# A change to a kernel

A Trainium2 kernel in raw Bass. Each change is traced through the code before it is run; then its result is given, and at the end why.

## The inputs

From the reference program:

~~~python
D_MODEL = 1024
BATCH = 1
SEQ = 256
DEPTH = 1
DEC_BATCH = 1
DEC_SEQ = 32
PAST_LEN = 512
CHUNK = 64
MIX_WIDTH = D_MODEL
GLA_HEADS = 4
GLA_VALUE_WIDTH = MIX_WIDTH // 2
GLA_KEY_WIDTH = GLA_VALUE_WIDTH // 2
GLA_HEAD_K = GLA_KEY_WIDTH // GLA_HEADS
GLA_HEAD_V = GLA_VALUE_WIDTH // GLA_HEADS
GLA_LOW_RANK = 16
GLA_GATE_NORMALIZER = 16.0
FOX_WIDTH = MIX_WIDTH - GLA_VALUE_WIDTH
FOX_HEAD_DIM = 64
FOX_HEADS = FOX_WIDTH // FOX_HEAD_DIM
FOX_Q_BLOCK = 128
IN_WIDTH = 2 * GLA_KEY_WIDTH + 2 * GLA_VALUE_WIDTH + GLA_LOW_RANK + 3 * FOX_WIDTH + FOX_HEADS
N_EXPERTS = 64
N_GROUPS = 8
TOPK_GROUPS = 4
TOP_K = 8
D_EXPERT = 256
D_SHARED = 256
ROUTED_SCALE = 2.5
EXPERT_BLOCK = 256
NORM_EPS = 1e-6
kernel_name = 'gla_fox_moe_adaln_stream_step'
_drawn_inputs = setup_inputs
def setup_inputs(seed: int = 0) -> dict:
    key = jax.random.key(seed)
    ks = jax.random.split(key, 32)
    def nrm(k, shape, s):
        return jax.random.normal(k, shape, jnp.float32) * s
    nl, d = DEPTH, D_MODEL
    return {
        'x_prompt': nrm(ks[0], (BATCH, SEQ, d), 1.0),
        'x_sample': nrm(ks[1], (DEC_BATCH, DEC_SEQ, d), 1.0),
        'state_gla': nrm(ks[2], (nl, DEC_BATCH, GLA_HEADS, GLA_HEAD_K, GLA_HEAD_V), 1.0),
        'cache_fox_k': nrm(ks[3], (nl, DEC_BATCH, PAST_LEN, FOX_HEADS, FOX_HEAD_DIM), 1.0),
        'cache_fox_v': nrm(ks[4], (nl, DEC_BATCH, PAST_LEN, FOX_HEADS, FOX_HEAD_DIM), 1.0),
        'cache_fox_logf': jax.nn.log_sigmoid(3.0 + nrm(ks[5], (nl, DEC_BATCH, PAST_LEN, FOX_HEADS), 1.0)),
        'c_prompt': nrm(ks[6], (BATCH, d), 1.0),
        'c_sample': nrm(ks[7], (DEC_BATCH, d), 1.0),
        'w_ada': nrm(ks[8], (nl, d, 6 * d), 0.5 * d ** -0.5),
        'b_ada': nrm(ks[9], (nl, 6 * d), 0.02),
        'g_norm_mix': 1.0 + nrm(ks[10], (nl, d), 0.05),
        'g_norm_ffn': 1.0 + nrm(ks[11], (nl, d), 0.05),
        'w_in': nrm(ks[12], (nl, d, IN_WIDTH), d ** -0.5),
        'w_gla_gk2': nrm(ks[13], (nl, GLA_LOW_RANK, GLA_KEY_WIDTH), GLA_LOW_RANK ** -0.5),
        'b_gla_gk': nrm(ks[14], (nl, GLA_KEY_WIDTH), 0.02),
        'g_gla_out': 1.0 + nrm(ks[15], (nl, GLA_HEAD_V), 0.05),
        'b_fox_f': jax.random.uniform(ks[16], (nl, FOX_HEADS), jnp.float32, 1.0, 5.0),
        'g_fox_out': 1.0 + nrm(ks[17], (nl, FOX_WIDTH), 0.05),
        'w_out': nrm(ks[18], (nl, MIX_WIDTH, d), MIX_WIDTH ** -0.5),
        'w_router': nrm(ks[19], (nl, d, N_EXPERTS), d ** -0.5),
        'b_router': nrm(ks[20], (nl, N_EXPERTS), 0.01),
        'w_exp_gate': nrm(ks[21], (nl, N_EXPERTS, d, D_EXPERT), d ** -0.5),
        'w_exp_up': nrm(ks[22], (nl, N_EXPERTS, d, D_EXPERT), d ** -0.5),
        'w_exp_down': nrm(ks[23], (nl, N_EXPERTS, D_EXPERT, d), D_EXPERT ** -0.5),
        'w_sh_gate': nrm(ks[24], (nl, d, D_SHARED), d ** -0.5),
        'w_sh_up': nrm(ks[25], (nl, d, D_SHARED), d ** -0.5),
        'w_sh_down': nrm(ks[26], (nl, D_SHARED, d), D_SHARED ** -0.5),
        'g_final': 1.0 + nrm(ks[27], (d,), 0.05),
    }
def setup_inputs(seed=0):
    import zlib
    import numpy as np
    out = dict(_drawn_inputs(seed))
    spreads = {}
    factors = {'cache_fox_logf': 2.96, 'b_gla_gk': 4.904, 'g_gla_out': 2.952, 'g_fox_out': 3.51}
    for name, (base, spread) in spreads.items():
        noise = np.random.default_rng([zlib.crc32(name.encode()), seed]).standard_normal(out[name].shape)
        drawn = base * np.exp(spread * noise) if base else spread * noise
        out[name] = jnp.asarray(drawn.astype(out[name].dtype))
    for name, factor in factors.items():
        out[name] = (out[name] * factor).astype(out[name].dtype)
    return out
~~~

## The kernel

This version passes the check below. Parts that the changes do not touch are left out, as marked.

~~~python
from contextlib import ExitStack
import concourse.bass as bass
from concourse import mybir
ALU = mybir.AluOpType
ACT = mybir.ActivationFunctionType
AX = mybir.AxisListType.X
F32 = mybir.dt.float32
BF16 = mybir.dt.bfloat16
F32R = mybir.dt.float32r
I32 = mybir.dt.int32
P = 128
D = 1024
KC = D // P
NP_, NS_ = 256, 32
N = NP_ + NS_
TN = [128, 128, 32]
T0 = [0, 128, 256]
PAST = 512
GH, GK, GV = 4, 64, 128
FH, FD = 8, 64
LR = 16
E, DE = 64, 256
NG, TOPG, TOPK = 8, 4, 8
RSCALE = 2.5
EPS = 1e-6
NEG = -1e30
BLK = 64
CAP = 64
MAXB = -(-N // CAP)
PAIRS = E // 2
C_GQ, C_GK, C_GV, C_GG, C_LR, C_FQ, C_FK, C_FV, C_FF = 0, 256, 512, 1024, 1536, 1552, 2064, 2576, 3088
SLOT = 2048
def layer(nc, x_prompt, x_sample, state_gla, cache_fox_k, cache_fox_v, cache_fox_logf, c_prompt, c_sample,
          w_ada, b_ada, g_norm_mix, g_norm_ffn, w_in, w_gla_gk2, b_gla_gk, g_gla_out, b_fox_f, g_fox_out,
          w_out, w_router, b_router, w_exp_gate, w_exp_up, w_exp_down, w_sh_gate, w_sh_up, w_sh_down, g_final,
          y_prompt, y_sample, st_prompt, st_sample, k_prompt, v_prompt, f_prompt, k_sample, v_sample, f_sample):
    ctx = ExitStack()
    place = {"at": nc.sbuf_base + (-nc.sbuf_base) % 64}
    def sb_at(name, shape, dt, at):
        return nc.alloc_sbuf_tensor_at(name, shape, dt, offset=at)
    def sb(name, shape, dt=F32):
        size = 2 if dt == BF16 else 4
        for s in shape[1:]:
            size *= s
        at = place["at"]
        place["at"] = at + size + (-size) % 64
        return sb_at(name, shape, dt, at)
    ident = sb("ident", [P, P])
    ones = sb("ones", [P, P])
    upper = sb("upper", [P, P])
    lower = sb("lower", [P, P])
    before = sb("before", [P, P])
    glamask = sb("glamask", [P, BLK])
    identb = sb("identb", [P, P], BF16)
    causal = sb("causal", [P, P], BF16)
    epst = sb("epst", [P, 1])
    g_mix = sb("g_mix", [P, KC])
    g_ffn = sb("g_ffn", [P, KC])
    g_fin = sb("g_fin", [P, KC])
    b_adaT = sb("b_adaT", [P, 6, KC])
    adaT = sb("adaT", [P, 6, 2, KC])
    gain1 = sb("gain1", [P, 2, KC])
    gain2 = sb("gain2", [P, 2, KC])
    g_gla = sb("g_gla", [P, 1])
    g_fox = sb("g_fox", [P, 4])
    b_gk = sb("b_gk", [P, 2])
    b_ff = sb("b_ff", [P, FH])
    b_rt = sb("b_rt", [P, E])
    w_gk2 = sb("w_gk2", [LR, 256])
    w_rt = sb("w_rt", [P, KC, E])
    w_lf = sb("w_lf", [P, KC, LR + FH])
    cT = sb("cT", [P, 2, KC])
    scT = sb("scT", [P, KC, 2])
    xT = sb("xT", [P, KC, N])
    rstdB = sb("rstdB", [P, N])
    hT = sb("hT", [P, KC, N])
    base = place["at"]
    RING = base
    NSLOT = 12
    FRONT = 6
    ring = [sb_at(f"ring{i}", [P, SLOT], F32, RING + 8192 * i) for i in range(NSLOT)]
    pair = [sb_at(f"pair{i}", [P, 2 * SLOT], F32, RING + 16384 * i) for i in range(FRONT // 2)]
    place["at"] = RING + 8192 * FRONT
    gqk = sb("gqk", [P, 4, N])
    zt = sb("zt", [P, 16, N])
    o_tok = sb_at("o_tok", [P, 3, D], F32, place["at"] - 4 * 16 * N)
    prob = [sb_at(f"prob{i}", [P, PAST + NS_], F32, place["at"] - 4 * 16 * N + 12288 + 2176 * i) for i in range(2)]
    whi = [sb_at(f"whi{i}", [P, KC, 256], F32R, place["at"] + 8192 * i) for i in range(2)]
    wlo = [sb_at("wlo0", [P, KC, 256], F32R, place["at"] + 16384)]
    toks = sb("toks", [P, 4, 3, 512])
    sq1 = sb_at("sq1", [P, KC, N], F32, place["at"])
    qA = sb("qA", [FD + 2, FH, N])
    kA = sb("kA", [FD + 2, FH, N])
    x_tok = sb_at("x_tok", [P, 3, D], F32, place["at"])
    wlo.append(sb_at("wlo1", [P, KC, 256], F32R, place["at"]))
    hhi = sb_at("hhi", [P, KC, N], F32R, place["at"] + 8192)
    hlo = sb_at("hlo", [P, KC, N], F32R, place["at"] + 8192 + 4 * KC * N)
    kS = sb("kS", [FD + 2, FH, PAST])
    cacheK = sb("cacheK", [P, 4, 512])
    probT = [sb_at(f"probT{i}", [P, 256], F32, place["at"] - 8192 + 1024 * i) for i in range(2)]
    cacheV = sb("cacheV", [P, 4, 512])
    sq = sb_at("sq", [P, KC, N], F32, place["at"])
    xn = sb_at("xn", [P, KC, N], F32, place["at"] + 9216)
    g_t = sb("g_t", [P, 2, N])
    kl_tok = sb_at("kl_tok", [P, 3, 256], F32, place["at"])
    g_a = sb("g_a", [P, 2, N])
    g_b = sb("g_b", [P, 2, N])
    junk = sb_at("junk", [P, 512], F32, place["at"])
    g_c = sb("g_c", [P, 2, N])
    sqsum1 = sb_at("sqsum1", [P, N], F32, place["at"])
    qe = sb("qe", [P, 2, N])
    ke = sb("ke", [P, 2, N])
    qb = sb("qb", [P, 2, N])
    kl = sb("kl", [P, 2, N])
    a_t = sb("a_t", [P, 2, 3, 2, BLK])
    states = sb("states", [P, 6, 2, GV])
    dec = sb("dec", [P, 2, 5])
    logf = sb("logf", [P, 3, FH])
    lf_t = sb("lf_t", [P, 3, FH])
    lf_m = sb("lf_m", [P, 3, FH])
    pastf = sb("pastf", [P, 4, FH])
    crow = sb("crow", [FH, 2, N])
    srow = sb("srow", [FH, PAST])
    glr = sb("glr", [LR, N])
    nmax = sb("nmax", [P, 24])
    rsum = sb("rsum", [P, 24])
    rinv = sb("rinv", [P, 24])
    ssq5 = sb("ssq5", [P, 3, 5])
    rs5 = sb("rs5", [P, 3, 5])
    mT = hT
    ada_row = sb("ada_row", [P, 512])
    assert place["at"] <= nc.sbuf_usable_end, (place["at"], nc.sbuf_usable_end)
    place["at"] = RING + 8192 * NSLOT
    acc = sb("acc", [P, KC, N])
    h2T = sb("h2T", [P, KC, N])
    actT = sb("actT", [P, 2, N])
    scoreT = sb_at("scoreT", [E, N], F32, place["at"])
    sil = sb("sil", [P, 2, N])
    sc = sb("sc", [P, 3, E])
    ch = sb("ch", [P, 3, E])
    top = sb("top", [P, 3 * NG, 8])
    gs = sb("gs", [P, 3, NG])
    t8 = sb("t8", [P, 3, 8])
    r_a = sb("r_a", [P, 3 * E])
    r_b = sb("r_b", [P, 3 * E])
    r_c = sb("r_c", [P, 3 * E])
    r_n = sb("r_n", [P, 3])
    restart = {w: sb(f"restart{w}", [P, 3 * w]) for w in (NG, E)}
    wrt = sb("wrt", [P, 3, E])
    posm = sb("posm", [P, 3, E + 2])
    w_hl = sb("w_hl", [P, 3, 2, E + 2], F32R)
    iota = sb("iota", [P, MAXB * CAP])
    iota_i = sb("iota_i", [P, MAXB * CAP], I32)
    mcount = sb("mcount", [1, PAIRS])
    nx = sb("nx", [1, PAIRS])
    nxc = sb("nxc", [1, PAIRS])
    table = sb("table", [1, 2 * PAIRS + E + 2], I32)
    rank_at = sb("rank_at", [E, E])
    rank_i = sb("rank_i", [E, E], I32)
    tie_i = sb("tie_i", [E, E + 1], I32)
    tie = sb("tie", [E, E + 1])
    e_col = sb("e_col", [E, 1])
    key = sb("key", [E, E + 1])
    rank = sb("rank", [E, 1])
    c_col = sb("c_col", [E, 1])
    onehot = sb("onehot", [E, E])
    h2hl = sb("h2hl", [P, 5, KC, P], F32R)
    yT = h2T
    yout = sb_at("yout", [P, 3, D], F32, place["at"] - 4 * 5 * D)
    sq2 = sb_at("sq2", [P, KC, N], F32, place["at"] - 4 * 3 * D)
    sel = sb("sel", [P, 3, 2, CAP], F32R)
    wp = sb("wp", [P, 3, 2, 2], F32R)
    comb = sb("comb", [P, N], F32R)
    ws = sb("ws", [P, 1])
    xs = sb("xs", [P, KC, P])
    xg = sb("xg", [P, KC, P])
    silg = sb("silg", [P, DE])
    hid = sb("hid", [P, DE])
    hidT = sb("hidT", [P, 2, P])
    yhi = sb("yhi", [P, D], F32R)
    ylo = sb("ylo", [P, D], F32R)
    sqsum2 = sb("sqsum2", [P, N])
    rstdT = sb("rstdT", [P, 3])
    assert place["at"] <= nc.sbuf_usable_end, (place["at"], nc.sbuf_usable_end)
    expert_w = [sb_at(f"expert_w{i}", [P, 3, SLOT], F32, RING + 3 * 8192 * i) for i in range(4)]
    psum = nc.alloc_psum_tensor("psum", [P, 8 * 512], F32)
    bank = [psum[:, 512 * i:512 * i + 512] for i in range(8)]
    crow_d = nc.dram_tensor("crow_d", [2, FH, N], F32, kind="Internal").ap()
    srow_d = nc.dram_tensor("srow_d", [FH, PAST], F32, kind="Internal").ap()
    def sem(name):
        return ctx.enter_context(nc.semaphore(name))
    s = {n: sem(n) for n in (
        "x_in c_in small_in cache_in state_in consts zeros xT_ps xT_ok sq_ok ssq_ps rstd_ok rinv_ok xn_ok sc_ok gains_in row_zeros ada_row ada_T ada_ok "
        "gain_ok hhi_act hhi_dve hT_act hT_dve hlo_ok whi_ok wlo_ok lf_zero lr_ps z_ps z_act z_dve narrow_ps glr_ok ff_ok lf_abs lf_ln logf_ok f_out crow_ps crow_ok crow_out rows_in ones_ok "
        "tok_ps tok_act tok_dve kv_out cK_ps cK_act cK_dve gate_ps gate_x gate_abs gate_ln cum_ok gexp_ok gprod_ok klT_ps klT_ok aT_ps aT_ok "
        "upd_ps state_ok st_out go_ps go_ok sc_ps max_ok exp_ok pT_ps pT_ok po_ps po_ok ssq_act rs_act on_ok mT_ps mT_act mT_dve "
        "mix_ps x1_ok d_chain a_chain w_used x2_sq h2n_ok h2_ok h2s_ok rt_ps rt_sc rtT_ps wrt_ok gu_ps sil_ok act_ok "
        "dn_ps acc_ok h2t_ps h2hi_ok h2lo_ok pos_ps rank_ok order_ps table_ok iota_ok rt_zeros sel_ok slots_ps ws_ok comb_ok xs_ps xs_ok xg_ps xg_ok pgu_ps sl_ok hid_ok hidT_ps hidT_ok yd_ps yhi_ok ylo_ok comb_ps fin_ok sqsum_ok y_act y_dve ssqT_ps rstdT_ok y_ok y_ok_dve out_done").split()}
    ring_in = [sem(f"ring_in{i}") for i in range(NSLOT)]
    wa = w_ada[0].rearrange("(p k) n -> p k n", k=KC)
    wi = w_in[0].rearrange("(p k) n -> p k n", k=KC)
    wo = w_out[0].rearrange("(j p) n -> p j n", p=P)
    GROUPS = [C_GQ, C_GV, C_GG, C_FQ, C_FK, C_FV]
    pieces = []
    for k in range(KC):
        pieces.append((wa[:, k, 0:2048], 1))
    for c in GROUPS:
        pieces.append((wi[:, :, c:c + 512], 2))
    for r in (1, 2):
        for k in range(KC):
            pieces.append((wa[:, k, 2048 * r:2048 * r + 2048], 1))
    for j in range(0, 8, 4):
        pieces.append((wo[:, j:j + 4, :], 2))
    at, slots_of, loads, owner, waits_of, turn = 0, [], [0] * NSLOT, {}, [], []
    for n, (_, w) in enumerate(pieces):
        assert w == 1 or at % 2 == 0
        sl = [(at + i) % FRONT for i in range(w)]
        at += w
        waits_of.append(max([owner[q] for q in sl if q in owner], default=-1))
        for q in sl:
            owner[q] = n
        slots_of.append(sl)
        loads[sl[0]] += 1
        turn.append(loads[sl[0]])
    FIRST_WIN, FIRST_R1, FIRST_WO = KC, KC + 6, KC + 6 + 2 * KC
    def half_group(g):
        return pair[slots_of[FIRST_WIN + g // 2][0] // 2][:, :].rearrange("p (k n) -> p k n", k=KC)[:, :, 256 * (g % 2):256 * (g % 2) + 256]
    def piece_in(eng, n):
        eng.wait_ge(ring_in[slots_of[n][0]], 16 * turn[n])
    def piece(n):
        return ring[slots_of[n][0]] if pieces[n][1] == 1 else pair[slots_of[n][0] // 2]
    SHARED = FRONT
    for q in range(3):
        loads[SHARED + q] += 1
    EARLY = 4
    SPREAD = 6
    assert (E - EARLY) % (2 * SPREAD) == 0
    FIRST_KEY = (N + 1) * E
    block = ctx.enter_context(nc.Block())
    small = [
        (g_mix[:, :], g_norm_mix[0].rearrange("(p k) -> p k", k=KC)),
        (g_ffn[:, :], g_norm_ffn[0].rearrange("(p k) -> p k", k=KC)),
        (g_fin[:, :], g_final.rearrange("(p k) -> p k", k=KC)),
        (b_adaT[:, :, :], b_ada[0].rearrange("(m p k) -> p m k", m=6, k=KC)),
        (g_gla[:, :], g_gla_out[0].rearrange("(p o) -> p o", o=1)),
        (g_fox[:, :], g_fox_out[0].rearrange("(j p) -> p j", p=P)),
        (b_gk[:, :], b_gla_gk[0].rearrange("(j p) -> p j", p=P)),
        (b_ff[:, :], b_fox_f[0].partition_broadcast(P)),
        (b_rt[:, :], b_router[0].partition_broadcast(P)),
        (w_gk2[:, :], w_gla_gk2[0]),
        (w_rt[:, :, :], w_router[0].rearrange("(p k) n -> p k n", k=KC)),
        (w_lf[:, :, 0:LR], wi[:, :, C_LR:C_LR + LR]),
        (w_lf[:, :, LR:], wi[:, :, C_FF:C_FF + FH]),
    ]
    SMALL = 16 * (len(small) - 4)
    NKEY = (128, 256, PAST + NS_)
    def score(u):
        b = 4 + 2 * (u % 2)
        return psum[:, 512 * b:512 * b + 1024]
    def divide(dve, i, link):
        n = TN[i]
        dve.wait_ge(s["po_ps"], 8 * i + 8)
        link(dve.reciprocal(rinv[0:n, 8 * i:8 * i + 8], rsum[0:n, 8 * i:8 * i + 8]))
        dve.tensor_tensor(o_tok[0:n, i, 512:1024].rearrange("t (h d) -> t h d", h=FH),
                          bank[2 + i % 2][0:n, :].rearrange("t (h d) -> t h d", h=FH),
                          rinv[0:n, 8 * i:8 * i + 8].unsqueeze(2).broadcast_to([n, FH, FD]), ALU.mult).then_inc(s["po_ok"], 1)
    def num(eng, v):
        return v if isinstance(v, int) else eng.snap(v)
    def pair_blocks(eng, b):
        b = num(eng, b)
        further = eng.value_load(table[0:1, bass.ds(b, 1)], min_val=0, max_val=MAXB - 1)
        first = eng.value_load(table[0:1, bass.ds(num(eng, b + PAIRS), 1)], min_val=0, max_val=PAIRS * MAXB - 1)
        return further, first
    def expert_at(eng, at, largest):
        return eng.value_load(table[0:1, bass.ds(num(eng, at + 2 * PAIRS), 1)], min_val=0, max_val=largest)
    def each_block(eng, b, body):
        further, first = pair_blocks(eng, b)
        with eng.If(further > 0):
            with eng.Fori(0, further) as j:
                body(eng.snap(first + j), j, False)
        body(eng.snap(first + further), further, True)
    def total_blocks(eng):
        further, first = pair_blocks(eng, PAIRS - 1)
        return eng.snap(first + further + 1)
    def update(b, c):
        w = 2 * (b // 2) % 4 + c
        return bank[2 if b == 4 else b % 2][:, GV * w:GV * w + GV]
    def inter(i, q):
        if i == 2:
            return bank[q][:, 0:256]
        return bank[6 + q][:, 256 * i:256 * i + 256]
    def y_half(y, i, q):
        return y[0:TN[i], i, :].rearrange("t (p k) -> t k p", k=KC)[:, 4 * q:4 * q + 4, :]
    def silu_gate(i):
        return toks[0:TN[i], 1, i, :]
    @block.sync
    def _(sp):
        for i, (src, tn) in enumerate(((x_prompt[0, 0:128], 128), (x_prompt[0, 128:256], 128), (x_sample[0], 32))):
            sp.dma_start(x_tok[0:tn, i, :], src).then_inc(s["x_in"], 16)
        for n, (src, w) in enumerate(pieces):
            if waits_of[n] >= 0:
                m = waits_of[n]
                if FIRST_WIN <= m < FIRST_R1:
                    sp.wait_ge(s["wlo_ok"], 2 * (m - FIRST_WIN) + 2)
                else:
                    sp.wait_ge(s["w_used"], m + 1 if m < FIRST_WIN else m + 1 - len(GROUPS))
            dst = piece(n)[:, :]
            if w == 2:
                dst = dst.rearrange("p (k n) -> p k n", n=src.shape[2])
            sp.dma_start(dst, src).then_inc(ring_in[slots_of[n][0]], 16)
        sp.wait_ge(s["x1_ok"], KC)
        sp.wait_ge(s["kv_out"], 96)
        sp.wait_ge(s["st_out"], 64)
        sp.wait_ge(s["f_out"], 32)
        for q, w, k in ((0, w_sh_gate, KC), (1, w_sh_up, KC), (2, w_sh_down, 2)):
            sp.dma_start(ring[SHARED + q][:, :], w[0].rearrange("(p k) n -> p (k n)", k=k)).then_inc(ring_in[SHARED + q], 16)
        GATE_UP, DOWN = ((0, w_exp_gate, KC), (1, w_exp_up, KC)), ((2, w_exp_down, 2),)
        def expert(u, e, parts):
            for q, w, k in parts:
                src = w[0].rearrange("e (p k) n -> e p (k n)", k=k)[bass.ds(e, 1)].rearrange("e p n -> (e p) n")
                sp.dma_start(expert_w[u][:, q, :], src).then_inc(ring_in[3 * u + q], 16)
        for u in range(4):
            sp.wait_ge(s["mix_ps"], KC)
            if u == 2:
                sp.wait_ge(s["dn_ps"], KC)
            expert(u, u, GATE_UP + DOWN)
        sp.wait_ge(s["table_ok"], 1)
        with sp.Fori(1, PAIRS // 2) as it:
            for u in range(2):
                further, first = pair_blocks(sp, it * 2 + (u - 2))
                done = sp.snap(first + further + 1)
                ab = [expert_at(sp, it * 4 + (2 * u + x), E - 1) for x in range(2)]
                sp.wait_ge(s["pgu_ps"], done)
                for x in range(2):
                    expert(2 * u + x, ab[x], GATE_UP)
                sp.wait_ge(s["yd_ps"], done)
                for x in range(2):
                    expert(2 * u + x, ab[x], DOWN)
    @block.scalar
    def _(act):
        act.dma_start(cT[:, 0, :], c_prompt[0].rearrange("(p k) -> p k", k=KC)).then_inc(s["c_in"], 16)
        act.dma_start(cT[:, 1, :], c_sample[0].rearrange("(p k) -> p k", k=KC)).then_inc(s["c_in"], 16)
        act.wait_ge(s["c_in"], 32)
        act.activation(scT[:, :, :].rearrange("p k g -> p g k"), cT[:, :, :], ACT.Silu).then_inc(s["sc_ok"], 1)
        with nc.allow_non_contiguous_dma(reason="vectors of a few hundred elements"):
            for dst, src in small[:4]:
                act.dma_start(dst, src).then_inc(s["gains_in"], 16)
        for k in range(KC):
            act.wait_ge(s["xT_ok"], k + 1)
            act.activation(sq[:, k, :], xT[:, k, :], ACT.Square).then_inc(s["sq_ok"], 1)
        act.wait_ge(s["consts"], 1)
        act.wait_ge(s["ssq_ps"], 1)
        act.activation(rstdB[:, :], bank[6][:, 0:N], ACT.Sqrt, bias=epst[:, 0:1], scale=1.0 / D).then_inc(s["rstd_ok"], 1)
        with nc.allow_non_contiguous_dma(reason="vectors of a few hundred elements"):
            for dst, src in small[4:]:
                act.dma_start(dst, src).then_inc(s["small_in"], 16)
        act.dma_start(pastf[:, :, :], cache_fox_logf[0, 0].rearrange("(j p) h -> p j h", p=P)).then_inc(s["cache_in"], 16)
        for c in range(2):
            act.dma_start(states[:, 4, c, :], state_gla[0, 0, 2 * c:2 * c + 2].rearrange("h k v -> (h k) v")).then_inc(s["state_in"], 16)
        def ada_rows(r, b):
            act.wait_ge(s["w_used"], KC * (r + 1))
            act.wait_ge(s["row_zeros"], 1)
            if r:
                act.wait_ge(s["ada_T"], r)
            for j in range(4):
                act.copy(ada_row[32 * j:32 * j + 2, :], bank[b][32 * j:32 * j + 2, :]).then_inc(s["ada_row"], 1)
        ada_rows(0, 5)
        def split_hi(g):
            piece_in(act, FIRST_WIN + g // 2)
            if g >= 2:
                act.wait_ge(s["z_ps"], 2 * g - 2)
            act.copy(whi[g % 2][:, :, :], half_group(g)).then_inc(s["whi_ok"], 1)
        split_hi(0)
        act.wait_ge(s["gain_ok"], 2)
        act.wait_ge(s["xn_ok"], 1)
        for out, done in ((hhi, "hhi_act"), (hT, "hT_act")):
            for k in range(KC):
                act.activation(out[:, k, 0:NP_], xn[:, k, 0:NP_], ACT.Identity, bias=adaT[:, 0, 0, k:k + 1],
                               scale=gain1[:, 0, k:k + 1]).then_inc(s[done], 1)
        split_hi(1)
        for c in range(1, 24, 2):
            act.wait_ge(s["z_ps"], c + 1)
            b = bank[c % 4]
            if c < 2:
                last = act.mul(gqk[:, c, :], b[:, 0:N], GK ** -0.5)
            elif c < 4:
                last = act.copy(gqk[:, c, :], b[:, 0:N])
            elif 12 <= c < 16:
                act.mul(qA[0:FD, 2 * (c - 12), :], b[0:FD, 0:N], FD ** -0.5)
                last = act.mul(qA[0:FD, 2 * (c - 12) + 1, :], b[FD:P, 0:N], FD ** -0.5)
            elif 16 <= c < 20:
                act.copy(kA[0:FD, 2 * (c - 16), :], b[0:FD, 0:N])
                act.copy(kA[0:FD, 2 * (c - 16) + 1, :], b[FD:P, 0:N])
                last = act.copy(zt[:, 8 + c - 16, :], b[:, 0:N])
            else:
                last = act.copy(zt[:, c - 4 if c < 12 else c - 8, :], b[:, 0:N])
            last.then_inc(s["z_act"], 1)
            if c // 2 + 2 < 12:
                split_hi(c // 2 + 2)
        act.dma_start(cacheK[:, :, :], cache_fox_k[0, 0].rearrange("(j p) h d -> p j (h d)", p=P)).then_inc(s["cache_in"], 16)
        act.dma_start(cacheV[:, :, :], cache_fox_v[0, 0].rearrange("(j p) h d -> p j (h d)", p=P)).then_inc(s["cache_in"], 16)
        act.wait_ge(s["lr_ps"], 1)
        act.copy(glr[:, :], bank[4][0:LR, 0:N]).then_inc(s["glr_ok"], 1)
        act.wait_ge(s["lf_abs"], 1)
        act.activation(logf[:, :, :], lf_t[:, :, :], ACT.Exp, scale=-1.0).then_inc(s["a_chain"], 1)
        act.wait_ge(s["a_chain"], 1)
        act.activation(lf_t[:, :, :], logf[:, :, :], ACT.Ln, bias=1.0).then_inc(s["lf_ln"], 1)
        act.wait_ge(s["gate_abs"], 1)
        act.activation(g_c[:, :, :], g_a[:, :, :], ACT.Exp, scale=-1.0).then_inc(s["a_chain"], 1)
        act.wait_ge(s["a_chain"], 2)
        act.activation(g_a[:, :, :], g_c[:, :, :], ACT.Ln, bias=1.0).then_inc(s["gate_ln"], 1)
        for c in range(4):
            act.wait_ge(s["cK_ps"], c + 1)
            act.copy(kS[0:FD, 2 * c + 1, :], bank[c][FD:P, :]).then_inc(s["cK_act"], 1)
        act.wait_ge(s["cum_ok"], 4)
        act.activation(qe[:, :, :], g_a[:, :, :], ACT.Exp).then_inc(s["gexp_ok"], 1)
        act.activation(ke[:, :, :], g_a[:, :, :], ACT.Exp, scale=-1.0).then_inc(s["gexp_ok"], 1)
        act.activation(qb[:, :, :], g_t[:, :, :], ACT.Exp).then_inc(s["gexp_ok"], 1)
        act.activation(kl[:, :, :], g_b[:, :, :], ACT.Exp).then_inc(s["gexp_ok"], 1)
        act.activation(dec[:, :, 0:4], g_t[:, :, BLK - 1:NP_:BLK], ACT.Exp).then_inc(s["gexp_ok"], 1)
        act.activation(dec[:, :, 4:5], g_t[:, :, N - 1:N], ACT.Exp).then_inc(s["gexp_ok"], 1)
        for i in range(3):
            act.wait_ge(s["tok_ps"], 3 + i + 1)
            act.activation(silu_gate(i), bank[4 + i][0:TN[i], :], ACT.Silu).then_inc(s["tok_act"], 1)
        ada_rows(1, 7)
        act.wait_ge(s["zeros"], 2)
        squares = [0]
        def square(i, j):
            lo, hi = (GV * j, GV * j + GV) if j < 4 else (512, 1024)
            if squares[0]:
                act.wait_ge(s["ssq_act"], squares[0])
            act.activation(junk[0:TN[i], 0:hi - lo], o_tok[0:TN[i], i, lo:hi], ACT.Square,
                           accum_out=ssq5[0:TN[i], i, j:j + 1]).then_inc(s["ssq_act"], 1)
            squares[0] += 1
        for u in range(24):
            i = u // 8
            act.wait_ge(s["max_ok"], u + 1)
            if u >= 2:
                act.wait_ge(s["pT_ps"], u - 1)
            act.activation(prob[u % 2][0:TN[i], 0:NKEY[i]], score(u)[0:TN[i], 0:NKEY[i]], ACT.Exp, bias=nmax[0:TN[i], u:u + 1],
                           accum_out=rsum[0:TN[i], u:u + 1]).then_inc(s["exp_ok"], 1)
            if u == KC:
                ada_rows(2, 3)
            if u < 12:
                square(u // 4, u % 4)
        act.wait_ge(s["po_ok"], 2)
        square(0, 4)
        square(1, 4)
        act.activation(rs5[:, :, 0:4], ssq5[:, :, 0:4], ACT.Sqrt, bias=epst[:, 0:1], scale=1.0 / GV).then_inc(s["rs_act"], 1)
        act.wait_ge(s["po_ok"], 3)
        square(2, 4)
        act.wait_ge(s["ssq_act"], 15)
        act.activation(rs5[:, :, 4:5], ssq5[:, :, 4:5], ACT.Sqrt, bias=epst[:, 0:1], scale=1.0 / 512).then_inc(s["rs_act"], 1)
        for j in range(0, 8, 2):
            act.wait_ge(s["mT_ps"], j + 1)
            act.mul(mT[:, j, :], bank[j % 4][:, 0:N], g_gla[:, 0:1] if j < 4 else g_fox[:, j - 4:j - 3]).then_inc(s["mT_act"], 1)
        for k in range(KC):
            act.wait_ge(s["x1_ok"], k + 1)
            act.activation(sq1[:, k, :], xT[:, k, :], ACT.Square).then_inc(s["x2_sq"], 1)
        act.wait_ge(s["ssq_ps"], 2)
        act.activation(rstdB[:, :], bank[6][:, 0:N], ACT.Sqrt, bias=epst[:, 0:1], scale=1.0 / D).then_inc(s["rstd_ok"], 1)
        for k in range(KC):
            act.wait_ge(s["h2n_ok"], k + 1)
            act.activation(h2T[:, k, 0:NP_], h2T[:, k, 0:NP_], ACT.Identity, bias=adaT[:, 3, 0, k:k + 1],
                           scale=gain2[:, 0, k:k + 1]).then_inc(s["h2_ok"], 1)
        act.wait_ge(s["rt_ps"], 1)
        act.activation(scoreT[:, :], bank[5][0:E, 0:N], ACT.Sigmoid).then_inc(s["rt_sc"], 1)
        for q in range(6):
            i = q // 2
            if q == 4:
                act.wait_ge(s["gu_ps"], 3)
                for j in range(2):
                    act.activation(sil[:, j, :], bank[j][:, 0:N], ACT.Silu).then_inc(s["sil_ok"], 1)
            act.wait_ge(s["h2t_ps"], q + 1)
            if q == 4:
                act.wait_ge(s["iota_ok"], 5)
            act.copy(h2hl[0:TN[i], 2 * i, 4 * (q % 2):4 * (q % 2) + 4, :], bank[4 + q % 2][0:TN[i], :].rearrange("t (k p) -> t k p", k=4)).then_inc(s["h2hi_ok"], 1)
        for k in range(KC):
            act.wait_ge(s["dn_ps"], k + 1)
            act.copy(acc[:, k, :], bank[5 + k % 2][:, 0:N]).then_inc(s["acc_ok"], 1)
        act.wait_ge(s["table_ok"], 1)
        def slots_in(n):
            for q in range(2):
                act.wait_ge(s["xs_ps"], num(act, n * 2 + (q + 1)))
                act.copy(xs[:, 4 * q:4 * q + 4, :], bank[q][:, :].rearrange("p (k n) -> p k n", k=4)).then_inc(s["xs_ok"], 1)
        def gathered(n):
            act.wait_ge(s["xg_ps"], num(act, n + 1))
            for q in range(2):
                last = act.copy(xg[:, 4 * q:4 * q + 4, :], bank[q][:, :].rearrange("p (k n) -> p k n", k=4))
            last.then_inc(s["xg_ok"], 1)
        def act_block(n):
            act.wait_ge(s["pgu_ps"], num(act, n + 1))
            act.activation(silg[:, :], bank[3][:, 0:DE], ACT.Silu).then_inc(s["sl_ok"], 1)
            slots_in(n + 1)
            act.wait_ge(s["hidT_ps"], num(act, n + 1))
            act.copy(hidT[:, :, :], bank[4][:, 0:2 * P].rearrange("p (j n) -> p j n", j=2)).then_inc(s["hidT_ok"], 1)
            gathered(n + 1)
            act.wait_ge(s["yd_ps"], num(act, n + 1))
            act.copy(yhi[:, :], psum[:, 4 * 512:6 * 512]).then_inc(s["yhi_ok"], 1)
        slots_in(0)
        gathered(0)
        with act.Fori(0, PAIRS // 2) as it:
            for u in range(2):
                each_block(act, it * 2 + u, lambda n, j, last: act_block(n))
        for k in range(KC):
            act.wait_ge(s["fin_ok"], k + 1)
            act.activation(sq2[:, k, :], acc[:, k, :], ACT.Square).then_inc(s["x2_sq"], 1)
            if k % 2 == 0:
                act.mul(yT[:, k, :], acc[:, k, :], g_fin[:, k:k + 1]).then_inc(s["y_act"], 1)
        act.wait_ge(s["ssqT_ps"], 1)
        for i in range(3):
            act.activation(rstdT[0:TN[i], i:i + 1], bank[6][0:TN[i], i:i + 1], ACT.Sqrt, bias=epst[0:TN[i], 0:1],
                           scale=1.0 / D).then_inc(s["rstdT_ok"], 1)
        for i in range(3):
            dst = y_sample[0] if i == 2 else y_prompt[0, 128 * i:128 * i + 128]
            act.wait_ge(s["rinv_ok"], i + 1)
            act.mul(y_half(yout, i, 0), bank[2 * i][0:TN[i], :].rearrange("t (k p) -> t k p", k=4),
                    rstdT[0:TN[i], i:i + 1]).then_inc(s["y_ok"], 1)
            act.wait_ge(s["y_ok"], i + 1)
            act.wait_ge(s["y_ok_dve"], i + 1)
            act.dma_start(dst, yout[0:TN[i], i, :]).then_inc(s["out_done"], 16)
        act.wait_ge(s["out_done"], 48)
    @block.gpsimd
    def _(pool):
        z = s["zeros"]
        pool.memset(ident[:, :], 0.0).then_inc(z, 1)
        pool.memset(ssq5[:, :, :], 1.0).then_inc(z, 1)
# ... lines 528 to 551 left out
        pool.wait_ge(s["consts"], 1)
        pool.memset(qA[FD:FD + 2, :, :], 1.0).then_inc(s["ones_ok"], 1)
        pool.wait_ge(s["ones_ok"], 1)
        pool.memset(kA[FD:FD + 2, :, :], 1.0).then_inc(s["ones_ok"], 1)
        pool.wait_ge(s["ones_ok"], 2)
        pool.memset(a_t[:, :, :, :, :], 0.0).then_inc(z, 1)
# ... lines 558 to 560 left out
        pool.wait_ge(s["z_ps"], 24)
        pool.memset(kS[FD:FD + 2, :, :], 1.0).then_inc(s["ones_ok"], 1)
        pool.wait_ge(s["ones_ok"], 3)
        pool.wait_ge(s["logf_ok"], 1)
# ... lines 565 to 570 left out
        pool.wait_ge(s["ones_ok"], 3)
        pool.dma_start(qA[FD + 1:FD + 2, :, :], crow_d[0:1]).then_inc(s["rows_in"], 16)
        pool.dma_start(kA[FD:FD + 1, :, :], crow_d[1:2]).then_inc(s["rows_in"], 16)
        pool.dma_start(kS[FD:FD + 1, :, :], srow_d.rearrange("(o h) n -> o h n", o=1)).then_inc(s["rows_in"], 16)
        pool.wait_ge(s["state_ok"], 10)
        for c in range(2):
# ... lines 577 to 583 left out
        def sum_squares(out, src, squared, summed):
            for k in range(1, KC):
                pool.wait_ge(s["x2_sq"], squared + k + 1)
                if k > 1:
                    pool.wait_ge(s["sqsum_ok"], summed + k - 1)
                pool.tensor_tensor(out[:, :], src[:, 0, :] if k == 1 else out[:, :], src[:, k, :], ALU.add).then_inc(s["sqsum_ok"], 1)
        sum_squares(sqsum1, sq1, 0, 0)
        pool.wait_ge(s["x1_ok"], KC)
        pool.wait_ge(s["kv_out"], 96)
        pool.memset(sc[:, :, :], 0.0)
# ... lines 594 to 634 left out
    def _(pe):
# ... lines 636 to 648 left out
        def ada(r, k, b):
            n = k if r == 0 else FIRST_R1 + KC * (r - 1) + k
            piece_in(pe, n)
            cols = piece(n)[:, :].rearrange("p (m q j) -> p m j q", m=2, j=KC)
            for j in range(4):
                last = mm(bank[b][32 * j:32 * j + 2, :].rearrange("g (j q) -> g j q", j=4), scT[:, k, :],
                          cols[:, j // 2, 4 * (j % 2):4 * (j % 2) + 4, :], start=k == 0, stop=k == KC - 1, tile_position=(0, 32 * j))
            last.then_inc(s["w_used"], 1)
        def ada_T(r, b):
            pe.wait_ge(s["ada_row"], 4 * r + 4)
            for j in range(4):
                last = tr(bank[b][:, P * j:P * j + P], ada_row[:, P * j:P * j + P], ident[:, :])
            last.then_inc(s["ada_T"], 1)
# ... lines 662 to 686 left out
        for i in range(3):
            for k in range(KC):
                last = mm(bank[5][0:TN[i], FH * i:FH * i + FH], hT[:, k, T0[i]:T0[i] + TN[i]], w_lf[:, k, LR:],
                          start=k == 0, stop=k == KC - 1)
        last.then_inc(s["narrow_ps"], 1)
# ... lines 692 to 704 left out
        cb = bank[4]
        mm(cb[0:FH, 0:128], logf[:, 0, :], upper[:, :], start=True, stop=True)
        mm(cb[0:FH, 128:256], logf[:, 0, :], ones[:, :], start=True, stop=False)
        mm(cb[0:FH, 128:256], logf[:, 1, :], upper[:, :], start=False, stop=True)
        mm(cb[0:FH, 256:N], logf[0:NS_, 2, :], upper[0:NS_, 0:NS_], start=True, stop=True).then_inc(s["crow_ps"], 1)
        for j in range(4):
            for t in range(j, 4):
                last = mm(bank[5][0:FH, P * j:P * j + P], pastf[:, t, :], (lower if t == j else ones)[:, :],
                          start=t == j, stop=t == 3)
        last.then_inc(s["crow_ps"], 1)
# ... lines 715 to 738 left out
        def blocks():
            for b in range(5):
                i, pb, n = b // 2, 64 * (b % 2), BLK if b < 4 else NS_
                yield b, i, pb, n
# ... lines 743 to 772 left out
        def scores(u):
# ... lines 774 to 776 left out
            else:
                pe.wait_ge(s["exp_ok"], u - 1)
            q = qA[:, h, T0[i]:T0[i] + TN[i]]
            out = score(u)[0:TN[i]]
            if i < 2:
# ... lines 782 to 791 left out
        def transposed(u):
            i, n = u // 8, TN[u // 8]
            pe.wait_ge(s["exp_ok"], u + 1)
            if u >= 2:
                pe.wait_ge(s["pT_ok"], u - 1)
            for t in range((NKEY[i] + P - 1) // P):
                w = min(P, NKEY[i] - P * t)
                last = tr(bank[u % 2][0:w, n * t:n * t + n], prob[u % 2][0:n, P * t:P * t + w], ident[0:n, 0:n])
            last.then_inc(s["pT_ps"], 1)
        def values(u):
# ... lines 802 to 808 left out
            for t in range(nt):
                w = min(P, NKEY[i] - P * t)
                v = cacheV[:, t, FD * h:FD * h + FD] if i == 2 and t < 4 else toks[0:w, 3, 2 if i == 2 else t, FD * h:FD * h + FD]
                last = mm(bank[2 + i % 2][0:n, FD * h:FD * h + FD], probT[u % 2][0:w, n * t:n * t + n], v, start=t == 0, stop=t == nt - 1)
            last.then_inc(s["po_ps"], 1)
        scores(0)
# ... lines 815 to 827 left out
        for j in range(8):
            if j >= 4:
                pe.wait_ge(s["mT_dve" if j % 2 else "mT_act"], (j - 4) // 2 + 1)
            for i in range(3):
                pe.wait_ge(s["on_ok"], 3)
                last = tr(bank[j % 4][:, T0[i]:T0[i] + TN[i]], o_tok[0:TN[i], i, P * j:P * j + P], ident[0:TN[i], 0:TN[i]])
            last.then_inc(s["mT_ps"], 1)
        pe.wait_ge(s["mT_act"], 4)
        pe.wait_ge(s["mT_dve"], 4)
        piece_in(pe, FIRST_WO)
        piece_in(pe, FIRST_WO + 1)
        for k in range(KC):
            if k >= 4:
                pe.wait_ge(s["x1_ok"], k - 3)
            for j in range(8):
                w = piece(FIRST_WO + j // 4)[:, :].rearrange("p (j n) -> p j n", j=4)[:, j % 4, k::KC]
                last = mm(bank[k % 4][:, 0:N], w, mT[:, j, :], start=j == 0, stop=j == 7)
            last.then_inc(s["mix_ps"], 1)
        pe.wait_ge(s["sqsum_ok"], KC - 1)
        mm(bank[6][:, 0:N], ones[:, :], sqsum1[:, :], start=True, stop=True).then_inc(s["ssq_ps"], 1)
# ... lines 848 to 852 left out
        def down(q0, wait_dn):
            wt = ring[q0 + 2][:, :].rearrange("p (j n) -> p j n", j=2)
            for k in range(KC):
                wait_dn(k)
                for j in range(2):
                    last = mm(bank[5 + k % 2][:, 0:N], wt[:, j, k::KC], actT[:, j, :], start=j == 0, stop=j == 1)
                last.then_inc(s["dn_ps"], 1)
        for q in range(3):
            pe.wait_ge(ring_in[SHARED + q], 16)
        def shared_gate_up(j, w):
            wt = ring[SHARED + w][:, :].rearrange("p (k n) -> p k n", k=KC)
            for k in range(KC):
                last = mm(bank[j + 2 * w][:, 0:N], wt[:, k, j::2], h2T[:, k, :], start=k == 0, stop=k == KC - 1)
            last.then_inc(s["gu_ps"], 1)
        def h2_tokens(i):
            for q in (2 * i, 2 * i + 1):
                if q >= 2:
                    pe.wait_ge(s["h2lo_ok"], q - 1)
                for k in range(4):
                    last = tr(bank[4 + q % 2][0:TN[i], P * k:P * k + P], h2T[:, 4 * (q % 2) + k, T0[i]:T0[i] + TN[i]], ident[:, :])
                last.then_inc(s["h2t_ps"], 1)
# ... lines 874 to 906 left out
        def gather(n, q):
            pe.wait_ge(s["sel_ok"], num(pe, n + 1))
            for t in range(5):
                last = mm(bank[q][:, :], sel[:, t // 2, :, :], h2hl[:, t, 4 * q:4 * q + 4, :], start=t == 0, stop=t == 4)
            last.then_inc(s["xs_ps"], 1)
        def gather_T(n, q):
            pe.wait_ge(s["xs_ok"], num(pe, n * 2 + (q + 1)))
            for k in range(4):
                last = tr(bank[q][:, P * k:P * k + P], xs[:, 4 * q + k, :], ident[:, :])
            if q:
                last.then_inc(s["xg_ps"], 1)
        def combine(n, k):
            pe.wait_ge(s["acc_ok"], num(pe, n * KC + (KC + k - 1)))
            mm(bank[6 + k % 2][:, 0:N], yhi[:, k::KC], comb[:, :], start=True, stop=False)
            mm(bank[6 + k % 2][:, 0:N], ylo[:, k::KC], comb[:, :], start=False, stop=True).then_inc(s["comb_ps"], 1)
# ... lines 922 to 972 left out
        def y_T(k):
            pe.wait_ge(s["y_dve" if k % 2 else "y_act"], k // 2 + 1)
            for i in range(3):
                tr(bank[2 * i + k // 4][0:TN[i], P * (k % 4):P * (k % 4) + P], yT[:, k, T0[i]:T0[i] + TN[i]], ident[:, :])
        pe.wait_ge(s["xg_ok"], num(pe, n + 1))
        pe.wait_ge(s["comb_ok"], num(pe, n + 1))
        LAG = 4
# ... lines 980 to 991 left out
    def _(dve):
        chain = [0]
        def link(ins):
            chain[0] += 1
            ins.then_inc(s["d_chain"], 1)
            dve.wait_ge(s["d_chain"], chain[0])
        def over_k(ap):
            return ap.unsqueeze(1).broadcast_to([P, KC, N])
# ... lines 1000 to 1006 left out
        def modulation(r, b):
            dve.wait_ge(s["ada_T"], r + 1)
            for g in range(2):
                last = dve.tensor_tensor(adaT[:, 2 * r:2 * r + 2, g, :].rearrange("p m (h j) -> p m h j", h=2),
                                         bank[b][:, :].rearrange("p (j m h x) -> p m h j x", j=4, m=2, h=2)[:, :, :, :, g],
                                         b_adaT[:, 2 * r:2 * r + 2, :].rearrange("p m (h j) -> p m h j", h=2), ALU.add)
                if g == 0:
                    link(last)
            last.then_inc(s["ada_ok"], 1)
            dve.wait_ge(s["ada_ok"], r + 1)
# ... lines 1017 to 1023 left out
        def split_lo(g):
            dve.wait_ge(s["whi_ok"], g + 1)
            dve.tensor_tensor(wlo[g % 2][:, :, :], half_group(g), whi[g % 2][:, :, :].bitcast(F32), ALU.subtract).then_inc(s["wlo_ok"], 1)
# ... lines 1027 to 1038 left out
        for c in range(0, 24, 2):
# ... lines 1040 to 1045 left out
            elif 12 <= c < 16:
                dve.tensor_scalar(qA[0:FD, 2 * (c - 12), :], b[0:FD, 0:N], FD ** -0.5, None, ALU.mult)
                last = dve.tensor_scalar(qA[0:FD, 2 * (c - 12) + 1, :], b[FD:P, 0:N], FD ** -0.5, None, ALU.mult)
            elif 16 <= c < 20:
                dve.tensor_copy(kA[0:FD, 2 * (c - 16), :], b[0:FD, 0:N])
                dve.tensor_copy(kA[0:FD, 2 * (c - 16) + 1, :], b[FD:P, 0:N])
                last = dve.tensor_copy(zt[:, 8 + c - 16, :], b[:, 0:N])
            else:
# ... lines 1054 to 1059 left out
        for i in range(3):
            last = dve.tensor_tensor(lf_t[0:TN[i], i, :], bank[5][0:TN[i], FH * i:FH * i + FH], b_ff[0:TN[i], :], ALU.add)
            if i == 2:
                last.then_inc(s["ff_ok"], 1)
# ... lines 1064 to 1082 left out
        for c in range(4):
            dve.wait_ge(s["cK_ps"], c + 1)
            dve.tensor_copy(kS[0:FD, 2 * c, :], bank[c][0:FD, :]).then_inc(s["cK_dve"], 1)
        dve.wait_ge(s["crow_ps"], 1)
        dve.tensor_copy(crow[:, 0, :], bank[4][0:FH, 0:N]).then_inc(s["crow_ok"], 1)
        dve.tensor_scalar(crow[:, 1, :], bank[4][0:FH, 0:N], -1.0, None, ALU.mult).then_inc(s["crow_ok"], 1)
        dve.wait_ge(s["crow_ps"], 2)
        dve.tensor_copy(srow[:, :], bank[5][0:FH, :]).then_inc(s["crow_ok"], 1)
        dve.wait_ge(s["gate_ln"], 1)
        link(dve.tensor_tensor(g_t[:, :, :], g_b[:, :, :], g_a[:, :, :], ALU.subtract))
# ... lines 1093 to 1098 left out
        def by_block(t, c):
            return t[:, c, 0:NP_].rearrange("p (b n) -> p b n", n=BLK)
        for c in range(2):
            def col(at):
                return g_t[:, c, at:NP_:BLK].unsqueeze(2).broadcast_to([P, 4, BLK])
            def scol(at):
                return g_t[:, c, at:at + 1].broadcast_to([P, NS_])
# ... lines 1106 to 1149 left out
        def maxima(u):
            i, n = u // 8, TN[u // 8]
            dve.wait_ge(s["sc_ps"], u + 1)
            dve.tensor_reduce(nmax[0:n, u:u + 1], score(u)[0:n, 0:NKEY[i]], AX, ALU.max, negate=True).then_inc(s["max_ok"], 1)
# ... lines 1154 to 1187 left out
        for j in range(1, 8, 2):
            dve.wait_ge(s["mT_ps"], j + 1)
            dve.tensor_scalar(mT[:, j, :], bank[j % 4][:, 0:N], g_gla[:, 0:1] if j < 4 else g_fox[:, j - 4:j - 3], None,
                              ALU.mult).then_inc(s["mT_dve"], 1)
        for k in range(KC):
            dve.wait_ge(s["mix_ps"], k + 1)
            dve.scalar_tensor_tensor(out=xT[:, k, 0:NP_], in0=bank[k % 4][:, 0:NP_], scalar=adaT[:, 2, 0, k:k + 1],
                                     in1=xT[:, k, 0:NP_], op0=ALU.mult, op1=ALU.add)
            dve.scalar_tensor_tensor(out=xT[:, k, NP_:N], in0=bank[k % 4][:, NP_:N], scalar=adaT[:, 2, 1, k:k + 1],
                                     in1=xT[:, k, NP_:N], op0=ALU.mult, op1=ALU.add).then_inc(s["x1_ok"], 1)
        dve.wait_ge(s["rstd_ok"], 2)
        link(dve.reciprocal(rstdB[:, :], rstdB[:, :]))
        dve.wait_ge(s["x1_ok"], KC)
        dve.wait_ge(s["gain_ok"], 4)
        for k in range(KC + 1):
# ... lines 1203 to 1208 left out
        def low_part(q):
            i, k = q // 2, 4 * (q % 2)
            if q == 4:
                dve.wait_ge(s["iota_ok"], 5)
            dve.wait_ge(s["h2hi_ok"], q + 1)
            low = h2hl[NS_:2 * NS_, 4, k:k + 4, :] if i == 2 else h2hl[:, 2 * i + 1, k:k + 4, :]
            dve.tensor_tensor(low, bank[4 + q % 2][0:TN[i], :].rearrange("t (k p) -> t k p", k=4),
                              h2hl[0:TN[i], 2 * i, k:k + 4, :].bitcast(F32), ALU.subtract).then_inc(s["h2lo_ok"], 1)
        def select(out, vals, width, k):
            thr = t8[:, :, k - 1:k].broadcast_to([P, 3, width])
            a, b, c = (t[:, 0:3 * width].rearrange("p (i e) -> p i e", i=3) for t in (r_a, r_b, r_c))
            dve.tensor_tensor(a, vals, thr, ALU.is_gt)
            link(dve.tensor_tensor(b, vals, thr, ALU.is_equal))
            dve.tensor_reduce(r_n[:, :], a, AX, ALU.add)
            link(dve.tensor_tensor_scan(r_c[:, 0:3 * width], restart[width][:, :], r_b[:, 0:3 * width], 0.0, ALU.mult, ALU.add))
            link(dve.tensor_tensor(c, c, r_n[:, :].unsqueeze(2).broadcast_to([P, 3, width]), ALU.add))
            link(dve.scalar_tensor_tensor(out=c, in0=c, scalar=float(k), in1=b, op0=ALU.is_le, op1=ALU.mult))
            link(dve.tensor_tensor(out, a, c, ALU.add))
# ... lines 1227 to 1295 left out
        def select_slots(b, at):
            for x in range(2):
                e = expert_at(dve, b * 2 + x, E + 1)
                dve.tensor_tensor(sel[:, :, x, :], iota[:, bass.ds(at, CAP)].unsqueeze(1).broadcast_to([P, 3, CAP]),
                                  posm[:, :, bass.ds(e, 1)].broadcast_to([P, 3, CAP]), ALU.is_equal)
                last = dve.tensor_copy(wp[:, :, :, x:x + 1], w_hl[:, :, :, bass.ds(e, 1)].bitcast(F32))
            last.then_inc(s["sel_ok"], 1)
        def add(n, k):
            dve.wait_ge(s["comb_ps"], num(dve, n * KC + (k + 1)))
            dve.wait_ge(s["acc_ok"], num(dve, n * KC + (k + 1)))
            dve.tensor_tensor(acc[:, k, :], bank[6 + k % 2][:, 0:N], acc[:, k, :], ALU.add).then_inc(s["acc_ok"], 1)
# ... lines 1307 to 1332 left out
        def finish(k):
            dve.wait_ge(s["acc_ok"], num(dve, n * KC + (KC + k + 1)))
            dve.scalar_tensor_tensor(out=acc[:, k, 0:NP_], in0=acc[:, k, 0:NP_], scalar=adaT[:, 5, 0, k:k + 1],
                                     in1=xT[:, k, 0:NP_], op0=ALU.mult, op1=ALU.add)
            dve.scalar_tensor_tensor(out=acc[:, k, NP_:N], in0=acc[:, k, NP_:N], scalar=adaT[:, 5, 1, k:k + 1],
                                     in1=xT[:, k, NP_:N], op0=ALU.mult, op1=ALU.add).then_inc(s["fin_ok"], 1)
        def scale(k):
            if k % 2:
                dve.wait_ge(s["fin_ok"], k + 1)
                dve.tensor_scalar(yT[:, k, :], acc[:, k, :], g_fin[:, k:k + 1], None, ALU.mult).then_inc(s["y_dve"], 1)
# ... lines 1343 to 1358 left out
_INS = ["x_prompt", "x_sample", "state_gla", "cache_fox_k", "cache_fox_v", "cache_fox_logf", "c_prompt", "c_sample",
        "w_ada", "b_ada", "g_norm_mix", "g_norm_ffn", "w_in", "w_gla_gk2", "b_gla_gk", "g_gla_out", "b_fox_f", "g_fox_out",
        "w_out", "w_router", "b_router", "w_exp_gate", "w_exp_up", "w_exp_down", "w_sh_gate", "w_sh_up", "w_sh_down", "g_final"]
_OUTS = [(1, NP_, D), (1, NS_, D), (1, 1, GH, GK, GV), (1, 1, GH, GK, GV), (1, 1, NP_, FH, FD), (1, 1, NP_, FH, FD),
         (1, 1, NP_, FH), (1, 1, NS_, FH, FD), (1, 1, NS_, FH, FD), (1, 1, NS_, FH)]
def kernel(**inputs):
    import numpy as _np
# ... lines 1366 to 1370 left out
    for name in _INS:
        a = _np.ascontiguousarray(inputs[name])
        arrays[f"in_{name}"] = a
        args.append(nc.dram_tensor(f"in_{name}", a.shape, _mybir.dt.from_np(a.dtype), kind="ExternalInput").ap())
    for i, shape in enumerate(_OUTS):
        args.append(nc.dram_tensor(f"out_{i}", shape, F32, kind="ExternalOutput").ap())
# ... lines 1377 to 1380 left out
~~~

## The check

Each version is built for the chip and then run in the instruction-level simulator with its race detector on. The run must end, and the outputs must be finite and agree with the reference within bounds. A version can fail by a data race, a semaphore race, a deadlock, NaN or inf, wrong values, a read of memory that it has not written, or a refusal by the build. The simulator fills memory that was never written with NaN and refuses most reads of bytes that still belong to an earlier tile.

## Change 1, to the kernel above

~~~diff
--- before.py
+++ after.py
@@ -308,7 +308,7 @@
             if w == 2:
                 dst = dst.rearrange("p (k n) -> p k n", n=src.shape[2])
             sp.dma_start(dst, src).then_inc(ring_in[slots_of[n][0]], 16)
-        sp.wait_ge(s["x1_ok"], KC)
+        sp.wait_ge(s["mT_ps"], KC)
         sp.wait_ge(s["kv_out"], 96)
         sp.wait_ge(s["st_out"], 64)
         sp.wait_ge(s["f_out"], 32)
@@ -319,11 +319,12 @@
             for q, w, k in parts:
                 src = w[0].rearrange("e (p k) n -> e p (k n)", k=k)[bass.ds(e, 1)].rearrange("e p n -> (e p) n")
                 sp.dma_start(expert_w[u][:, q, :], src).then_inc(ring_in[3 * u + q], 16)
-        for u in range(4):
-            sp.wait_ge(s["mix_ps"], KC)
-            if u == 2:
-                sp.wait_ge(s["dn_ps"], KC)
+        expert(3, 3, GATE_UP + DOWN)
+        sp.wait_ge(s["mix_ps"], KC)
+        for u in range(2):
             expert(u, u, GATE_UP + DOWN)
+        sp.wait_ge(s["dn_ps"], KC)
+        expert(2, 2, GATE_UP + DOWN)
         sp.wait_ge(s["table_ok"], 1)
         with sp.Fori(1, PAIRS // 2) as it:
             for u in range(2):
~~~

### Trace

1. Hunks, both in the `sp` block.
- Hunk 1: `sp.wait_ge(s["x1_ok"], KC)` becomes `sp.wait_ge(s["mT_ps"], KC)`. It gates the three shared-expert DMAs into `ring[6..8]` (semaphores `ring_in[6..8]`) and all later loads.
- Hunk 2: the early expert loads go from order 0,1,2,3 to 3,0,1,2. Expert 3 (`expert_w[3]`, `ring_in[9..11]`) now precedes the `mix_ps` and `dn_ps` waits. Experts 0,1 follow `mix_ps >= 8`, expert 2 follows `dn_ps >= 8`.

2. Byte map, offsets from `RING`.
- `ring[0..5]`: 0..49152.
- `ring[6..8]` = `expert_w[2]`: 49152..73728.
- `expert_w[3]`: 73728..98304.
- `gqk` (4·288·4 = 4608): 49152..53760.
- `zt` (18432): 53760..72192. `o_tok`: 53760..66048. `prob`: 66048..70400.
- `toks` (4·3·512·4 = 24576): 72192..96768, sharing bytes with `whi[0]`, `whi[1]`, `wlo0`.
- `sq1` and `qA` (8·288·4 = 9216): both 96768..105984.
- So the shared loads cover `gqk`, `zt`, `o_tok`, `prob` and the first 1536 bytes of `toks`. Expert 3 covers the rest of `toks` and 98304 − 96768 = 1536 bytes of `qA`/`sq1`. `sq1[:, 0, :]` is 96768..97920 and `sq1[:, 1, :]` starts at 97920.

3. Hunk 1: is everything under `ring[6..8]` dead at `mT_ps >= 8`?
- PE runs `tr(bank[j % 4]..., o_tok[0:TN[i], i, P * j:P * j + P], ...)` for j = 0..7, with `last.then_inc(s["mT_ps"], 1)` per j. j=0 gives 1, j=4 gives 5, j=7 gives 8.
- The Trainium skill, "PSUM — Partial Sum Buffer", states that matmuls start and complete in program order. At 8, all PE reads of `o_tok` are done, and so are earlier PE reads of `prob` and `toks`.
- The transposes wait `on_ok >= 3`. The DVE lines that increment `on_ok` and read `o_tok` or `silu_gate` are left out, as are parts of `scores` and `values`.
- ACT's `square` reads of `o_tok` are closed on ACT by `act.wait_ge(s["ssq_act"], 15)` before the second `rs_act` increment; the consumer of `rs_act` is in the unseen lines.
- DMA readers stay covered by `kv_out >= 96`, `st_out >= 64`, `f_out >= 32`.
- `mT = hT` lies below `RING`, `sqsum1` far above 98304. No printed line touches 49152..73728 under an old name after `mT_ps = 8`.

4. Can `mT_ps >= 8` be met wrongly or block? Only PE increments it, eight times. PE reaches that loop with pieces that SP issued earlier in its queue. The `wo` pieces are also issued before the wait, so no cycle forms.

5. Hunk 2, experts 0 and 1. They write 0..49152, where the `wo` pieces sit in `pair`. The last reader is the matmul carrying `mix_ps`; `sp.wait_ge(s["mix_ps"], KC)` still precedes both loads. Closed by that line.

6. Expert 2 overwrites `ring[6..8]`, read by `shared_gate_up` and `down`. `sp.wait_ge(s["dn_ps"], KC)` still precedes it. `ring_in[6..8]` reaches 16 from the shared load, which PE awaits before `down`, so the second increment stays ordered after that wait. `ring_in[9..11]` gets its first 16 from expert 3 alone.

7. Expert 3: which waits went away? Before, it stood behind `x1_ok >= 8`, `mix_ps >= 8` and, through u == 2, `dn_ps >= 8`. Now only `mT_ps >= 8` and the three output waits precede it. The third part, q = 2 (`w_exp_down`), writes 90112..98304 on all 128 partitions.

8. Is the tail 96768..98304 free then?
- As `qA`: its readers are the score matmuls, earlier on PE than the `mT_ps` transposes. That use is finished.
- As `sq1`: ACT runs `act.wait_ge(s["x1_ok"], k + 1)` then `act.activation(sq1[:, k, :], xT[:, k, :], ACT.Square)`. k=0 writes 96768..97920; k=1 writes 97920..99072, of which 384 bytes overlap; k=2..7 lie outside.
- Pool's `sum_squares(sqsum1, sq1, 0, 0)` at k=1 reads `src[:, 0, :]` and `src[:, 1, :]` after `x2_sq >= 2`.
- `x1_ok` follows `mix_ps`, which follows `mT_ps = 8`. These accesses therefore come after the point where SP may issue the DMA.

9. Does anything order the DMA against them? SP issues it without waiting on `x2_sq` or `sqsum_ok`. ACT's printed block has no wait on `ring_in[11]`, and its chain `x1_ok` ← `mix_ps` ← `piece_in(pe, FIRST_WO)` uses `ring_in` of front slots only. In the old order the chain was `sqsum_ok >= 7` (PE, before the `ssq_ps` matmul), then `down`, then `dn_ps >= 8`, then the load. That chain is gone for expert 3. The DMA write and ACT's write of `sq1[:, 0:2, :]`, and Pool's read of them, are unordered.

10. Weighing. No shape, operand or allocation changes, so the build should accept it; steps 4 to 6 show no deadlock or semaphore fault. The overlap in step 9 exists on every schedule. If the DMA lands first, ACT corrupts the last 384 floats per partition of expert 3's down weights; if later, the second norm is corrupted. Wrong values would show only at the end, while the race detector should flag the unordered access to 96768..98304 when it occurs. The forecast is a data race between the expert 3 down-weight load and `sq1`.

Verdict before the run: it fails with a data race (chance of passing: 4 in 100).

### Result

The version failed with a data race.

~~~text
RaceCondition: Single-core race (core 0)
WRITE(sq1_102) without proper synchronization with prior op WRITE(expert_w3_196) that updates ring_in11 to 16, but this WRITE only waited on ring_in11 >= 0. The prior op is SDMA packets on HWDGE queue of SP (qSPDynamicHW) engines 0,1,2,3,4,5,6,7,8,9,10,11,12,13,14,15 (#40 on engine 0).
Prior Instruction I-270 :  SP DMACopy out=[dt.float32@expert_w3_196_set+4096:[[6144, 128], [1, 2048]]] in=[dt.float32@in_w_exp_down_set+786432:[[2048, 128], [1, 2048]]] queue=qSPDynamicHW mode=Copy oob_is_err=True cce_op=AluOpType.bypass single_packet=False ant_dge_precooked=True  update:S[ring_in11]+=16
Current Instruction I-744 : ACT Activation wait:S[x1_ok]>=1 out=[dt.float32@sq1_102_set:[[2304, 128], [1, 288]]] in=[dt.float32@xT_75_set:[[2304, 128], [1, 288]], 0, 1, 0] func=ActivationFunctionType.Square  update:S[x2_sq]++1
~~~

## Trying a fix

Steps 8 and 9 found this fault: I-270 is expert 3's `w_exp_down` load, and I-744 is ACT's k = 0 write of `sq1`, unordered against `ring_in11` reaching 16. Only `DOWN` reaches past 96768, so only it needs the `dn_ps` wait back; `GATE_UP` can stay early.

~~~diff
--- before.py
+++ after.py
@@ -320,5 +320,5 @@
                 src = w[0].rearrange("e (p k) n -> e p (k n)", k=k)[bass.ds(e, 1)].rearrange("e p n -> (e p) n")
                 sp.dma_start(expert_w[u][:, q, :], src).then_inc(ring_in[3 * u + q], 16)
-        expert(3, 3, GATE_UP + DOWN)
+        expert(3, 3, GATE_UP)
         sp.wait_ge(s["mix_ps"], KC)
         for u in range(2):
@@ -326,4 +326,5 @@
         sp.wait_ge(s["dn_ps"], KC)
         expert(2, 2, GATE_UP + DOWN)
+        expert(3, 3, DOWN)
         sp.wait_ge(s["table_ok"], 1)
         with sp.Fori(1, PAIRS // 2) as it:
~~~

The early part of expert 3 now ends at 90112, below `sq1` at 96768. Its down load follows `dn_ps >= 8`, which comes after Pool's sums and so after the squares. Each `ring_in` still receives one first increment of 16, and no wait is added. The remaining risk is a reader of `toks` or `o_tok` in left-out lines that `mT_ps` does not cover, though the failed run reported none before this fault. Chance of passing: 92 in 100.

The patched version passed the check.

The run confirms that with `DOWN` behind `dn_ps >= 8` no race remains in the simulator; the patched version was not run on a chip. This cures the fault. It gives up the early issue of expert 3's down load; its gate and up loads stay early. A wait of `sqsum_ok >= 1` before that load would already follow every access to the shared bytes. Neither hunk was tested alone.

## Why change 1 failed

The rule is that another use by a compute engine, a read or a write, of bytes that a DMA fills must be ordered after that DMA's completion, or the DMA must be issued only after that use is over. The Trainium skill, "DMA: Bandwidth & Descriptors", gives the first half: only the full 16 means that the data has landed. The original kernel used the second half, through `pe.wait_ge(s["sqsum_ok"], KC - 1)` and `dn_ps`.

A chip could be harmed too (not run): nothing in the code orders the load against these accesses there either.

The trace in hindsight. Steps 8 and 9 decided it: step 8 set `sq1` against the tail of the down-weight load, and step 9 showed the lost chain through `sqsum_ok` and `dn_ps`. Both hold.

Step 10 went too far with "if later, the second norm is corrupted". That needs the load to change the shared bytes after ACT wrote them and before Pool's k = 1 sum has read them. A load that writes them only after that sum harms neither value, so wrong values do not follow on every schedule; the missing order does.

Step 3 rested on left-out lines: the DVE increments of `on_ok`, the consumer of `rs_act`, parts of `scores` and `values`. Step 8's claim that `qA` is finished leaned on the partly printed `scores`. The patched version keeps `sp.wait_ge(s["mT_ps"], KC)` and the early `GATE_UP` of expert 3, so the race detector finds the order over `ring[6..8]` and 73728..90112 closed in the simulator. It no longer tests an early write over `qA`, since `DOWN` now comes late. The trace named no second fault; Pool's read of `sq1` belongs to the same overlap and goes with the repair.

To carry over. When a load is moved ahead of its waits in a kernel with hand-placed aliased SBUF tensors, compute the byte range of its destination and list every name in that range, including those first written after the new issue point, not only those whose readers have finished. Then find what orders the load against each use.
